# A change to a kernel

A Trainium2 kernel in raw Bass. Each change is traced through the code before it is run; then its result is given, and at the end why.

## The inputs

From the reference program:

~~~python
D_MODEL = 1024
BATCH = 1
SEQ = 1024
DEPTH = 1
N_META = 16
MIX_WIDTH = D_MODEL
MIX_A = MIX_WIDTH // 2
MIX_B = MIX_WIDTH - MIX_A
N_POOL_GROUPS = 4
POOL_GROUP_DIM = MIX_A // N_POOL_GROUPS
POOL_WINDOWS = (2, 4, 8, 16)
N_CONV_HEADS = 8
CONV_WIDTH = 3
MIX_IN = MIX_A + 3 * MIX_B
N_PEER_HEADS = 8
N_KEYS = 128
N_EXPERTS = N_KEYS * N_KEYS
D_QUERY = 256
D_QUERY_HALF = D_QUERY // 2
PEER_TOPK = 16
TOKEN_BLOCK = 128
EPS = 1e-6
kernel_name = "hymba_pool_shortconv_peer_layer"
_drawn_inputs = setup_inputs
def setup_inputs(seed: int = 0) -> dict:
    key = jax.random.key(seed)
    ks = jax.random.split(key, 16)
    f32 = jnp.float32
    nrm = lambda k, shape, scale: jax.random.normal(k, shape, f32) * scale
    gain = lambda k, shape: 1.0 + 0.02 * jax.random.normal(k, shape, f32)
    return {
        "x": jax.random.normal(ks[0], (BATCH, SEQ, D_MODEL), f32),
        "meta_tokens": nrm(ks[1], (N_META, D_MODEL), 1.0),
        "norm_mix_g": gain(ks[2], (DEPTH, D_MODEL)),
        "w_in": nrm(ks[3], (DEPTH, D_MODEL, MIX_IN), D_MODEL ** -0.5),
        "pool_w": nrm(ks[4], (DEPTH, N_POOL_GROUPS, POOL_GROUP_DIM, POOL_GROUP_DIM), POOL_GROUP_DIM ** -0.5),
        "pool_scale": 1.0 + 0.1 * jax.random.normal(ks[5], (DEPTH, MIX_A), f32),
        "conv_w": nrm(ks[6], (DEPTH, CONV_WIDTH, MIX_B), CONV_WIDTH ** -0.5),
        "norm_a_g": gain(ks[7], (DEPTH, MIX_A)),
        "norm_b_g": gain(ks[8], (DEPTH, MIX_B)),
        "w_out": nrm(ks[9], (DEPTH, MIX_WIDTH, D_MODEL), MIX_WIDTH ** -0.5),
        "norm_ffn_g": gain(ks[10], (DEPTH, D_MODEL)),
        "w_query": nrm(ks[11], (DEPTH, D_MODEL, N_PEER_HEADS * D_QUERY), D_MODEL ** -0.5),
        "sub_keys": nrm(ks[12], (DEPTH, N_PEER_HEADS, 2, N_KEYS, D_QUERY_HALF), D_QUERY_HALF ** -0.5),
        "expert_u": nrm(ks[13], (DEPTH, N_EXPERTS, D_MODEL), D_MODEL ** -0.5),
        "expert_v": nrm(ks[14], (DEPTH, N_EXPERTS, D_MODEL), 0.5),
        "norm_final_g": gain(ks[15], (D_MODEL,)),
    }
def setup_inputs(seed=0):
    import zlib
    import numpy as np
    out = dict(_drawn_inputs(seed))
    spreads = {}
    factors = {'meta_tokens': 2.734,
     'norm_a_g': 30.076,
     'norm_b_g': 31.472,
     'norm_final_g': 23.553,
     'norm_ffn_g': 16.868}
    for name, (base, spread) in spreads.items():
        noise = np.random.default_rng([zlib.crc32(name.encode()), seed]).standard_normal(out[name].shape)
        drawn = base * np.exp(spread * noise) if base else spread * noise
        out[name] = __import__('jax').numpy.asarray(drawn.astype(out[name].dtype))
    for name, factor in factors.items():
        out[name] = (out[name] * factor).astype(out[name].dtype)
    return out
~~~

## The kernel

This version passes the check below. Parts that the changes do not touch are left out, as marked.

~~~python
import concourse.bass as bass
from concourse import mybir
from concourse.alu_op_type import AluOpType as ALU
from contextlib import ExitStack
import numpy as np
FP32 = mybir.dt.float32
U32 = mybir.dt.uint32
BF16 = mybir.dt.bfloat16
ACT = mybir.ActivationFunctionType
AX = mybir.AxisListType
P = 128
D = 1024
KD = D // P
SEQ, META = 1024, 16
GW = 256
GT = GW // P
GRPS = SEQ // GW
COLS = GW + META
TILES = SEQ // P
NG = 4
HEADS, KEYS, TOPK = 8, 128, 16
HP = 2 * HEADS
HK = HEADS * TOPK
EPS = 1e-6
LOWEST = -3.0e38
BASE = (0, 256, 512, 768)
DENSE_TILES = 4
DT = DENSE_TILES * P
GATHERED = TILES - DENSE_TILES
GATHERED_RANK = {0: 0, 3: 1, 6: 2, 7: 3}
SCATTER_RANK = 1
DENSE_RANK = {2: 0, 4: 1, 5: 2}
TABLED = len(DENSE_RANK)
DENSE_PLACE = {SCATTER_RANK: 0, **{r: 1 + t for r, t in DENSE_RANK.items()}}
TILE = [BASE[r // GT] // P + r % GT for r in range(TILES)]
DENSE_TILE = [TILE[r] for r in DENSE_PLACE]
GATHERED_TILE = [TILE[r] for r in GATHERED_RANK]
DENSE_OF = [[r for r in DENSE_PLACE if r // GT == n] for n in range(GRPS)]
SUB = 2 * P
WSLOTS = 4
RING = 8
PAIRS = 4
CAND = 64
HOTS = 8
HOTBUFS = 3
BATCHES = TABLED * P // HOTS
CHUNK = 32
STAGES = 2
CHUNKS = DT // CHUNK
FIRST_CHUNK = P // CHUNK
TABLE_CHUNKS = CHUNKS - FIRST_CHUNK
ZEROED = 4
GJ = 4
HALF_GROUPS = KEYS // GJ
VJ = 8
GROUPS = KEYS // VJ
SUMS = 2 * DENSE_TILES
USLOTS = 4
GSLOTS = VJ + 2
EARLY = GSLOTS
BETWEEN = 6
ROUTES_AFTER = 3
AFTER_BATCH = [8 * x + 5 for x in range(BETWEEN)]
FILL = [[(f"conv{g}", 4.0) for g in range(4)] + [("gate", gate), ("y", y), ("outp", outp), ("query", query)]
        for gate, y, outp, query in ((0.0, 0.0, 0.0, 0.0), (4.0, 22.0, 10.0, 68.0), (4.0, 22.0, 10.0, 68.0), (0.0, 15.0, 0.0, 66.0))]
HOT_FILL = 1.0
DENSE_SPEED = 1.0
FIRST_FILL = 42.0
KEYS_ROWS = 3
def program(nc, hT, x_rows, w_all, sub_keys, pool_w, small, rows_g, expert_u, expert_v, uT, out):
    h2_d = nc.dram_tensor("h2_scratch", (TILES, P, D), FP32, kind="Internal").ap()
    xf_d = nc.dram_tensor("xf_scratch", (TILES, P, D), FP32, kind="Internal").ap()
    xfT_d = nc.dram_tensor("xfT_scratch", (P, KD, DT), FP32, kind="Internal").ap()
    g_d = nc.dram_tensor("gate_tables", (HALF_GROUPS, P, CHUNKS, GJ * CHUNK), FP32, kind="Internal").ap()
# ... lines 75 to 109 left out
    ROWS = [("u", 0), ("u", 1), ("v", 0), ("u", 2), ("v", 1), ("u", 3), ("v", 2), ("v", 3)]
    first_row = {s: HK * i for i, s in enumerate(ROWS)}
    LAST_ROW = HK * len(ROWS)
    ctx = ExitStack()
    with ctx:
        def sb(name, shape, dt=FP32):
            return ctx.enter_context(nc.sbuf_tensor(name, shape, dt))
        def sem(name):
            return ctx.enter_context(nc.semaphore(name))
        ARENA = 34528
        arena = sb("arena", [P, ARENA])
        def at(offset, *shape):
            n = int(np.prod(shape))
            assert offset + n <= ARENA, (offset, shape)
            v = arena[:, offset:offset + n]
            return v.rearrange("p (a b) -> p a b", a=shape[0]) if len(shape) == 2 else v
# ... lines 126 to 128 left out
        SQ = 12288 + 2 * KD * COLS
        sq, h2b = at(SQ, KD, COLS), at(SQ, GT, D)
        PROJ = SQ + KD * COLS
# ... lines 132 to 134 left out
        REST = PROJ + 20 * COLS + D
# ... lines 136 to 144 left out
        hots = at(12288, HOTBUFS * 2 * HOTS, KEYS).rearrange("p (c s t) j -> p c s t j", c=HOTBUFS, s=2)
        tables = at(18432, STAGES * KEYS, CHUNK).rearrange("p (c j) t -> p c j t", c=STAGES)
        routeT = at(26624, 3, TABLED * P)
# ... lines 148 to 165 left out
        ones = sb("ones", [P, P])
        iota = sb("iota", [P, KEYS])
# ... lines 168 to 191 left out
        psum = ctx.enter_context(nc.psum_tensor("pairs", [P, PAIRS, 1024], FP32))
# ... lines 193 to 236 left out
        exped = sem("exped")
        row_in = [sem(f"row_in{i}") for i in range(RING)]
        rows_used = sem("rows_used")
        gelu_done = sem("gelu_done")
        h3_ready = sem("h3_ready")
        root_done = sem("root_done")
        out_ready = sem("out_ready")
        out_kept = sem("out_kept")
        s_shifted = sem("s_shifted")
        s_exped = sem("s_exped")
        s_gates = sem("s_gates")
        zero_ready = sem("zero_ready")
        zeroed = sem("zeroed")
        scattered = sem("scattered")
        d_shifted = sem("d_shifted")
        d_exped = sem("d_exped")
        d_gates = sem("d_gates")
        turned = sem("turned")
        turned_out = sem("turned_out")
        hot_first = sem("hot_first")
        hot_gated = sem("hot_gated")
        table_full = sem("table_full")
        table_out = sem("table_out")
        table_kept = [sem(f"table_kept{i}") for i in range(STAGES)]
        first_kept = sem("first_kept")
        xfT_in = sem("xfT_in")
        u_in = [sem(f"u_in{i}") for i in range(USLOTS)]
        v_in = [sem(f"v_in{i}") for i in range(VJ)]
        g_in = [sem(f"g_in{i}") for i in range(2)]
        s_full = sem("s_full")
        act_ready = sem("act_ready")
        w_ready = sem("w_ready")
        o_full = sem("o_full")
        o_added = sem("o_added")
        d_h2_in = sem("d_h2_in")
        d_root = sem("d_root")
        d_out = sem("d_out")
        def full(step):
            return position[step] + 1
        def width(n):
            return COLS if n == 0 else GW
        def empty(step):
            return emptied_count[position[step]]
        def of_tile(d, t):
            return d[t, :, :]
        g_flat = g_d.rearrange("g p c n -> (g p c n)").unsqueeze(1)
        zeros = junk[:].rearrange("p a b -> p (a b)").bitcast(FP32)[:, 0:FIRST_CHUNK * GJ * CHUNK]
        LAST_STEP = len(steps)
        ACT_STEPS = evictor.count("act")
        COST = {"keys": 6.8, "cands": 1.4, "pairs": 6.2, "digits": 3.7, "pick": 5.4, "keep": 1.2, "spread": 1.5, "route": 1.0, "row": 1.35}
        PLACES_US = 10.0
        def ranking_of(r):
            return ([("keys", r, q) for q in range(4)] + [("cands", r, 0)] + [("pairs", r, q) for q in range(2)]
                    + [("digits", r, 0), ("pick", r, 0), ("keep", r, 0)])
        def ranking_of_two(r, keys):
            one, two = ranking_of(r), ranking_of(r + 1)
            return one[:8] + two[:keys] + one[8:] + two[keys:]
        plan, to_rank, ranked = {}, [], set()
        rows, since_digits = 0, 0.0
        def take(us):
            nonlocal rows, since_digits
            got, spent = [], 0.0
            since_digits += 100.0
            while spent < us:
                row_ready = rows < 2 * HK and list(GATHERED_RANK)[rows // HK] in ranked
                if to_rank and not (to_rank[0][0] == "pick" and since_digits < PLACES_US):
                    unit = to_rank.pop(0)
                elif row_ready:
# ... lines 305 to 316 left out
        TURN_US, QUERY_US = 17.0, 14.2
        def step_at(n, where, us):
            if where == "query":
                i = int((us - TURN_US) // QUERY_US)
                return ("query", n, min(i, 3)) if i >= 0 else ("turn", n, GT - 1)
            return {"conv0": ("bcv", n, 1), "conv1": ("bcv", n, 2), "conv2": ("bcv", n, 3), "conv3": ("bcv", n, 4),
                    "gate": ("bcv", n, 5), "y": ("pool", n, 0) if n < GRPS - 1 else ("turn", n, GT - 1), "outp": ("ynorm", n, 0)}[where]
# ... lines 324 to 375 left out
        for i, (unit, c) in enumerate(zip(late, cost)):
            if i == first_fill:
                order += items[:VJ]
                done = VJ
            if unit[0] == "pick" and held:
                order.append(held.pop())
            if unit[0] == "digits":
                held.append(unit)
            else:
                order.append(unit)
            if held and done + 2 < len(items) and all(k == "sum" for k, _, _ in items[done:done + 3]):
                order.append(held.pop())
            if i < first_fill:
                continue
            share = (c - cost[first_fill]) / (cost[-1] - cost[first_fill])
            until = min(len(items), VJ + int((len(items) - VJ) * share * DENSE_SPEED))
            order += items[done:until]
            done = until
        order += items[done:]
        for t in reversed(range(DENSE_TILES)):
            at_item = order.index(("sum", GROUPS - 1, min(2 * t + 3, SUMS - 1)))
            order.insert(at_item + 1, ("dense_out", t, 0))
        order.append(("finish", tail, 0))
        beside = {x: [] for x in range(KEYS)}
        x, early = 0, [t for t in range(2) if first_row["u", t] + HK <= rows]
        for kind, a, b in order:
            if kind == "gate":
                x = a
            elif kind == "row" and (a + 1) % HK == 0 and ROWS[a // HK][0] == "u":
                if early is None:
                    beside[x].append(("dots", ROWS[a // HK][1]))
                else:
                    early.append(ROWS[a // HK][1])
            elif kind == "digits":
                beside[x].append(("places", a))
            elif kind == "keys" and (a, b) == (TILES - 1, 3):
                beside[x] += [("exp", 0)] + [("dots", t) for t in early]
                early = None
            elif kind == "keep" and a == TILES - 1:
                beside[x].append(("exp", 1))
            elif kind == "total":
                beside[x].append(("root", a))
            elif kind == "finish":
                beside[x].append(("store", a))
            elif kind == "sum" and a == GROUPS - 1 and b % 2 == 1:
                beside[x].append(("dense_root", b // 2))
        block = ctx.enter_context(nc.Block())
        @block.sync
        def _(sp):
            def load_x(n):
                if n >= 2:
                    sp.wait_ge(pe_step, full(("query", n - 2, 3)))
                    if DENSE_OF[n - 2]:
                        sp.wait_ge(xfT_kept[n - 2], 16 * len(DENSE_OF[n - 2]))
                sp.dma_start(xnT[n % 2][:, :, 0:GW], hT[:, :, BASE[n] + META:BASE[n] + COLS]).then_inc(xT_loaded[n], 16)
            loads = [0]
            def load_w():
                k = loads[0]
                loads[0] += 1
                if k >= WSLOTS:
                    _, by, count = uses[k - WSLOTS]
                    sp.wait_ge(pe_step if by == "step" else w_freed, count)
                sp.dma_start(wslot[k % WSLOTS].rearrange("p k n -> p (k n)"), w_all[uses[k][0], :, :]).then_inc(w_loaded[k % WSLOTS], 16)
            for s in range(2):
                sp.dma_start(xnT[0][:, s * NG:(s + 1) * NG, :], hT[:, s * NG:(s + 1) * NG, BASE[0]:BASE[0] + COLS]).then_inc(x_first[s], 16)
# ... lines 441 to 447 left out
            for n in range(GRPS):
                for i in range(20 if n + 1 < GRPS else 18):
                    load_w()
                    if i == 0 and 2 <= n + 1 < GRPS:
                        load_x(n + 1)
            sp.wait_ge(pe_step, LAST_STEP)
            for n in range(GRPS):
                if DENSE_OF[n]:
                    sp.wait_ge(xfT_kept[n], 16 * len(DENSE_OF[n]))
            sp.dma_start(xfT, xfT_d).then_inc(xfT_in, 16)
            def load_u(x):
                if x >= USLOTS:
                    sp.wait_ge(s_full, x - USLOTS + 1)
                sp.dma_start(uslot[:, x % USLOTS, :], uT[x, :, :]).then_inc(u_in[x % USLOTS], 16)
            def load_v(g, j):
                if g > 0:
                    sp.wait_ge(o_full, g * SUMS)
                x = g * VJ + j
                sp.dma_start(vrows[:, j, :], v_rows[:, x * D:(x + 1) * D]).then_inc(v_in[j], 16)
            def load_gates(h):
                if h >= 2:
                    sp.wait_ge(w_ready, GJ * (h - 2) + GJ)
                sp.dma_start(gtab[h % 2].rearrange("p c j t -> p c (j t)"), g_d[h, :, :, :]).then_inc(g_in[h % 2], 16)
            for x in range(USLOTS):
                load_u(x)
            next_u = USLOTS
            for c in range(TABLE_CHUNKS):
                while next_u - USLOTS < BETWEEN and AFTER_BATCH[next_u - USLOTS] < (c + 1) * (CHUNK // HOTS):
                    load_u(next_u)
                    next_u += 1
                sp.wait_ge(table_out, (c + 1) * (CHUNK // 4))
                to, of = g_d[:, :, FIRST_CHUNK + c, :].rearrange("g p n -> p g n"), tables[:, c % STAGES].rearrange("p (g j) t -> p g (j t)", j=GJ)
                if c < TABLE_CHUNKS - 1:
                    sp.dma_start(to, of).then_inc(table_kept[c % STAGES], 16)
                else:
                    sp.dma_start(to[:, 0:2], of[:, 0:2]).then_inc(first_kept, 16)
                    sp.dma_start(to[:, 2:], of[:, 2:]).then_inc(table_kept[c % STAGES], 16)
            sp.wait_ge(table_full, 2 * BATCHES)
            for j in range(3):
                load_v(0, j)
            def stage_kept(c):
                sp.wait_ge(table_kept[c], 16 * ((TABLE_CHUNKS - 1 - c) // STAGES + 1))
            last_stage = (TABLE_CHUNKS - 1) % STAGES
            assert last_stage == STAGES - 1
            for c in range(last_stage):
                stage_kept(c)
            sp.wait_ge(first_kept, 16)
            sp.wait_ge(scattered, 16 * HK)
            load_gates(0)
            for j in range(3, VJ):
                load_v(0, j)
            stage_kept(last_stage)
            load_gates(1)
            for t in range(DENSE_TILES):
                sp.dma_start(sums[:, t, :], of_tile(h2_d, DENSE_TILE[t])).then_inc(d_h2_in, 16)
            while next_u < EARLY + USLOTS:
                load_u(next_u)
                next_u += 1
            pending = []
            for kind, a, b in dense:
                if kind == "tile":
                    if EARLY <= a < KEYS - USLOTS:
                        load_u(a + USLOTS)
                    if pending:
                        load_v(*pending.pop(0))
                    if a % GJ == 0 and 0 < a and a // GJ + 1 < HALF_GROUPS:
                        load_gates(a // GJ + 1)
                elif b == SUMS - 1 and a + 1 < GROUPS:
                    for j in range(3):
                        load_v(a + 1, j)
                    pending = [(a + 1, j) for j in range(3, VJ)]
            for t in range(DENSE_TILES):
                sp.wait_ge(d_out, t + 1)
                sp.dma_start(of_tile(out, DENSE_TILE[t]), sums[:, t, :]).then_inc(out_kept, 16)
        @block.gpsimd
        def _(pool):
            pool.wait_ge(const_dve, 1)
            nc.gpsimd.affine_select(out=ident[:], in_=ident[:], compare_op=ALU.is_equal, fill=0.0, base=0,
                                    pattern=[[-1, P]], channel_multiplier=1).then_inc(const_pool, 1)
            nc.gpsimd.iota(iota[:], [[1, KEYS]], base=0, channel_multiplier=0,
                           allow_small_or_imprecise_dtypes=True).then_inc(const_pool, 1)
            nc.gpsimd.iota(token_u[:, 0:1], [[0, 1]], base=0, channel_multiplier=1).then_inc(const_pool, 1)
            nc.gpsimd.memset(zeros, 0.0).then_inc(zero_ready, 1)
            head_after = [rows_by[1 if h < 3 else 2] + RING - 1 for h in range(HEADS)]
            def scatter(h):
                if h == 0:
                    pool.wait_ge(zeroed, 16 * ZEROED)
                    pool.wait_ge(s_gates, 1)
                else:
                    pool.wait_ge(scattered, 16 * TOPK * h)
                for k in range(h * TOPK, (h + 1) * TOPK):
                    nc.gpsimd.indirect_dma_start(out=g_flat, out_offset=bass.IndirectOffsetOnAxis(ap=place[:, k:k + 1], axis=0),
                                                 in_=gate[:, k:k + 1], in_offset=None, compute_op=ALU.add).then_inc(scattered, 16)
            def load_xf(t):
                rank = list(GATHERED_RANK)[t]
                pool.wait_ge(kept[rank % GT], 32 * (rank // GT + 1))
                if t >= 2:
                    pool.wait_ge(rows_used, first_row["u", t - 2] + HK)
                pool.dma_start(xf[:, t % 2, :], of_tile(xf_d, GATHERED_TILE[t])).then_inc(xf_in[t % 2], 16)
            for i, (table, t) in enumerate(ROWS):
                if table == "u":
                    load_xf(t)
                    if t == 2:
                        pool.wait_ge(routed, GATHERED)
                        pool.dma_start(g_final, rows_g[:, D:2 * D]).then_inc(g_final_in, 16)
                    pool.wait_ge(routed, t + 1)
                else:
                    if t == 0:
                        pool.wait_ge(keyed, 4 * TILES)
                    else:
                        pool.wait_ge(rows_used, first_row["v", t - 1] + 1)
                    pool.dma_start(h2, of_tile(h2_d, GATHERED_TILE[t])).then_inc(h2_in, 16)
                for k in range(HK):
                    r = HK * i + k
                    if r >= RING:
                        pool.wait_ge(rows_used, r - RING + 1)
                    nc.gpsimd.indirect_dma_start(out=ring[:, r % RING, :], out_offset=None, in_=expert_u if table == "u" else expert_v,
                                                 in_offset=bass.IndirectOffsetOnAxis(ap=idx[:, t, k:k + 1], axis=0)).then_inc(row_in[r % RING], 16)
                    for h in range(HEADS):
                        if head_after[h] == r:
                            scatter(h)
        @block.tensor
        def _(pe):
            pe.wait_ge(const_dve, 2)
            pe.wait_ge(const_pool, 2)
            used = [0]
            def next_w():
                k = used[0]
                used[0] += 1
                pe.wait_ge(w_loaded[k % WSLOTS], 16 * (k // WSLOTS) + 16)
                return wslot[k % WSLOTS]
            def chunk(out_, w, c, xn):
                for k in range(KD):
                    last = nc.tensor.matmul(out_, w[:, k, c * P:(c + 1) * P], xn[:, k, :], start=(k == 0), stop=(k == KD - 1))
                return last
            for s, (kind, n, i) in enumerate(steps):
                pair = psum[:, s % PAIRS, :]
                if s >= PAIRS:
                    pe.wait_ge(emptied[evictor[s - PAIRS]], emptied_count[s - PAIRS])
                if kind == "sumsq":
                    parts = KD if n == 0 else 2
                    for k in range(parts):
                        if n == 0 and k % NG == 0:
                            pe.wait_ge(x_squared, 2 if k else 1)
                        elif n > 0 and k == 0:
                            pe.wait_ge(x_added, n)
                        last = nc.tensor.matmul(pair[:, 0:width(n)], ones[:], sq[:, k, 0:width(n)], start=(k == 0), stop=(k == parts - 1))
                elif kind == "pa":
                    if i % 2 == 0:
                        w = next_w()
                    for k in range(KD):
                        if i == 0:
                            pe.wait_ge(xn_ready, KD * n + k + 1)
                        last = nc.tensor.matmul(pair[:, 0:width(n)], w[:, k, i % 2 * P:(i % 2 + 1) * P], xnT[n % 2][:, k, 0:width(n)],
                                                start=(k == 0), stop=(k == KD - 1))
# ... lines 603 to 606 left out
                elif kind == "pool":
                    if n == 0:
                        pe.wait_ge(const_in, 48)
                    for g in range(NG):
                        pe.wait_ge(pooled, n * NG + g + 1)
                        last = nc.tensor.matmul(pair[:, g * GW:(g + 1) * GW], poolw[:, g, :], yT[:, g, :], start=True, stop=True)
                elif kind == "ynorm":
                    pe.wait_ge(y_added, n + 1)
                    for c in range(2):
                        last = nc.tensor.matmul(pair[:, c * GW:(c + 1) * GW], ones[:], sq[:, c * NG, 0:GW], start=True, stop=True)
                elif kind == "outp":
# ... lines 618 to 620 left out
                    for q in range(2):
                        for k in range(NG):
                            if t == 0 and q == 0:
                                pe.wait_ge(y_ready, KD * n + NG * half + k + 1)
                            last = nc.tensor.matmul(pair[:, q * 512:(q + 1) * 512], yT[:, NG * (1 - half) + k, t * P:(t + 1) * P],
                                                    w_out[q].rearrange("p k n -> p (k n)")[:, k * 512:(k + 1) * 512],
                                                    start=(k == 0), stop=(k == NG - 1))
                elif kind == "turn":
                    pe.wait_ge(xf_ready, n * GT + i + 1)
                    for k in range(KD):
                        last = nc.tensor.transpose(pair[:, k * P:(k + 1) * P], xfb[:, i, k * P:(k + 1) * P], ident[:])
                elif kind == "query":
                    if i == 0:
                        pe.wait_ge(act_emptied, empty(("turn", n, GT - 1)))
                    for c in range(4):
                        if c % 2 == 0:
# ... lines 637 to 640 left out
                elif kind == "route":
                    pe.wait_ge(d_gates, 1)
                    for m in range(3):
                        last = nc.tensor.transpose(pair[:, m * P:(m + 1) * P], route[:, m, 0, :], ident[:])
                elif kind == "score":
                    if i == 0:
                        pe.wait_ge(act_emptied, empty(("query", n, 3)))
                    t, m = i // 2, i % 2
                    for c in range(HEADS):
                        hp = m * HEADS + c
                        q = projb[:, hp, META + t * P:META + (t + 1) * P] if hp < 12 else abuf[n % 2][:, hp - 12, t * P:(t + 1) * P]
                        last = nc.tensor.matmul(pair[:, c * KEYS:(c + 1) * KEYS], q, skT[:, hp * KEYS:(hp + 1) * KEYS], start=True, stop=True)
                last.then_inc(pe_step, 1)
            pe.wait_ge(act_emptied, ACT_STEPS)
            def turn_routes(t):
                for m in range(3):
                    last = nc.tensor.transpose(bank[4 + t][:, m * P:(m + 1) * P], route[:, m, t, :], ident[:])
                last.then_inc(turned, 1)
            def score_tile(x):
                pe.wait_ge(u_in[x % USLOTS], 16 * (x // USLOTS) + 16)
                if x >= 4:
                    pe.wait_ge(act_ready, x - 3)
                for k in range(KD):
                    last = nc.tensor.matmul(score_bank[x], uslot[:, x % USLOTS, k * P:(k + 1) * P], xfT[:, k, :],
                                            start=(k == 0), stop=(k == KD - 1))
                last.then_inc(s_full, 1)
            for b in range(BATCHES):
                c = b % HOTBUFS
                pe.wait_ge(hot_gated, b + 1)
                if b % 2 == 1:
                    pe.wait_ge(hot_first, b // 2 + 1)
                for m in range(2):
                    if 2 * b + m >= 4:
                        pe.wait_ge(table_out, 2 * b + m - 3)
                    for q in range(4):
                        last = nc.tensor.matmul(g_bank[(2 * b + m) % 4][:, q * KEYS:(q + 1) * KEYS], hots[:, c, 0, 4 * m + q, :],
                                                hots[:, c, 1, 4 * m + q, :], start=True, stop=True)
                    last.then_inc(table_full, 1)
                if b == ROUTES_AFTER:
                    pe.wait_ge(d_gates, 2)
                    for t in range(1, TABLED):
                        turn_routes(t)
                if b in AFTER_BATCH:
                    x = AFTER_BATCH.index(b)
                    if x == 0:
                        pe.wait_ge(xfT_in, 16)
                        pe.wait_ge(turned_out, TABLED - 1)
                    score_tile(x)
            for x in range(BETWEEN, EARLY):
                score_tile(x)
            pe.wait_ge(table_out, 2 * BATCHES)
            for kind, a, n in dense:
                if kind == "tile":
                    if a >= EARLY:
                        score_tile(a)
                else:
                    g, t, half = a, n // 2, n % 2
                    if g == 0 and n == 0:
                        pe.wait_ge(act_ready, EARLY)
                    if g * SUMS + n >= 4:
                        pe.wait_ge(o_added, g * SUMS + n - 3)
                    for j in range(VJ):
                        x = g * VJ + j
                        if n == 0:
                            pe.wait_ge(v_in[j], 16 * g + 16)
                            pe.wait_ge(w_ready, x + 1)
                        last = nc.tensor.matmul(o_bank[n % 4], gated[:, x % GSLOTS, t * P:(t + 1) * P], vrows[:, j, half * 512:(half + 1) * 512],
                                                start=(j == 0), stop=(j == VJ - 1))
                    last.then_inc(o_full, 1)
        @block.scalar
        def _(act):
            act.wait_ge(const_dve, 3)
            def square_x(n):
                act.wait_ge(xT_loaded[n], 16)
                if n >= 2:
                    for t in range(GT):
                        act.wait_ge(kept[t], 32 * (n - 1))
                nc.scalar.activation(sq[:, :, 0:GW], xnT[n % 2][:, :, 0:GW], ACT.Square).then_inc(x_squared, 1)
            def load_xt(n, t):
                if t == 0:
                    act.wait_ge(conv_done, NG * n + NG)
                elif n > 0:
                    act.wait_ge(dve_emptied, empty(("outp", n - 1, GT - 1)))
                act.dma_start(xt[t], of_tile(x_rows, BASE[n] // P + t)).then_inc(xt_loaded[t], 16)
            def spread_after(step):
                if step == exp_after:
                    act.wait_ge(s_shifted, 1)
                    nc.scalar.activation(gate[:], gate[:], ACT.Exp).then_inc(s_exped, 1)
            def pick_places(r):
                act.wait_ge(digits_ready, r + 1)
                if r == 0:
                    act.wait_ge(place16_ready, 1)
                for a in range(TOPK):
                    last = nc.scalar.activation(pick_hot[:, a], digit[:].rearrange("p h s k -> p k (h s)"),
                                                ACT.Square, scale=32.0, bias=place16[:, a:a + 1])
                last.then_inc(hot_ready, 1)
            def picked_after(step):
                for r in picks_after.get(step, ()):
                    pick_places(r)
# ... lines 740 to 744 left out
            for kind, n, i in steps:
                if kind == "outp":
                    if i >= GT:
# ... lines 748 to 750 left out
                        act.drain()
                        nc.scalar.activation(col[:, 5 + t:6 + t], col[:, 1 + t:2 + t], ACT.Sqrt, bias=eps, scale=1.0 / D).then_inc(std_ready, 1)
                    spread_after((kind, n, i))
                    picked_after((kind, n, i))
                    continue
                if kind == "ynorm":
                    act.wait_ge(y_summed, n + 1)
                    nc.scalar.activation(ycol[:, 1, :], ycol[:, 0, :], ACT.Sqrt, bias=eps, scale=1.0 / (NG * P)).then_inc(y_root, 1)
                    picked_after((kind, n, i))
                    continue
# ... lines 761 to 769 left out
                if kind == "pool":
# ... lines 771 to 775 left out
                    for g in range(NG):
                        act.wait_ge(conv_done, NG * n + g + 1)
                        nc.scalar.activation(yT[:, NG + g, :], projb[:, 2 * g + 1, 0:GW], ACT.Copy, scale=g_ab[:, NG + g:NG + g + 1]).then_inc(y_ready, 1)
                act.wait_ge(pe_step, full((kind, n, i)))
                pair = psum[:, position[kind, n, i] % PAIRS, :]
                halves = pair.rearrange("p (c t) -> p c t", c=2)[:, :, 0:width(n)]
                if kind == "sumsq":
                    if n > 0:
                        act.wait_ge(xn_ready, KD * n)
                    nc.scalar.activation(std[:, 0:width(n)], pair[:, 0:width(n)], ACT.Sqrt, bias=eps, scale=1.0 / D).then_inc(act_emptied, 1)
                elif kind == "pa":
                    if n > 0 and i == 0:
# ... lines 788 to 792 left out
                elif kind == "pool":
                    for g in range(NG):
                        nc.scalar.activation(yT[:, g, :], pair[:, g * GW:(g + 1) * GW], ACT.Copy, scale=g_pool[:, g:g + 1]).then_inc(y_ready, 1)
                    for g in range(NG):
                        last = nc.scalar.activation(sq[:, g, 0:GW], pair[:, g * GW:(g + 1) * GW], ACT.Square, scale=pscale[:, g:g + 1])
# ... lines 798 to 803 left out
                elif kind == "query":
                    to = projb[:, 4 * i:4 * i + 4, META:COLS] if i < 3 else abuf[n % 2][:, :, 0:GW]
                    nc.scalar.activation(to, pair.rearrange("p (c t) -> p c t", c=4), ACT.Copy).then_inc(act_emptied, 1)
                    for rank in DENSE_OF[n] if i == 0 else ():
                        t = rank % GT
# ... lines 809 to 811 left out
                elif kind == "route":
                    nc.scalar.activation(routeT[:, :, 0:P], pair[:, 0:3 * P].rearrange("p (m k) -> p m k", m=3), ACT.Copy).then_inc(act_emptied, 1)
                elif kind == "score":
                    nc.scalar.activation(scores[i // 2][:, (i % 2) * D:(i % 2 + 1) * D], pair, ACT.Copy).then_inc(act_emptied, 1)
                spread_after((kind, n, i))
                picked_after((kind, n, i))
                if (kind, n, i) == ("query", GRPS - 1, 1):
                    act.wait_ge(d_shifted, TABLED - 1)
                    nc.scalar.activation(route[:, 2, 0:TABLED - 1, :], route[:, 2, 0:TABLED - 1, :], ACT.Exp).then_inc(d_exped, 1)
                if kind == "bcv" and n == 0 and i < ZEROED:
                    g = HALF_GROUPS // ZEROED
                    act.wait_ge(zero_ready, 1)
                    act.dma_start(g_d[i * g:(i + 1) * g, :, 0:FIRST_CHUNK, :].rearrange("g p c n -> p g (c n)"),
                                  zeros.unsqueeze(1).to_broadcast([P, g, FIRST_CHUNK * GJ * CHUNK])).then_inc(zeroed, 16)
            for n in range(GRPS):
                if DENSE_OF[n]:
                    act.wait_ge(xfT_kept[n], 16 * len(DENSE_OF[n]))
            for t in range(GT):
                act.wait_ge(kept[t], 32 * GRPS)
            def turn_out(t):
                act.wait_ge(turned, t)
                nc.scalar.activation(routeT[:, :, t * P:(t + 1) * P], bank[4 + t][:, 0:3 * P].rearrange("p (m k) -> p m k", m=3), ACT.Copy).then_inc(turned_out, 1)
            def first_hots(b):
                c = b % HOTBUFS
                if b >= HOTBUFS:
                    act.wait_ge(table_full, 2 * (b - HOTBUFS) + 2)
                for t in range(HOTS):
                    nc.scalar.activation(hots[:, c, 0, t, :], iota[:], ACT.Square, scale=-1.0, bias=routeT[:, 0, b * HOTS + t:b * HOTS + t + 1])
                act.drain()
                nc.scalar.activation(hots[:, c, 0], hots[:, c, 0], ACT.Relu, scale=-4.0, bias=ones[:, 0:1]).then_inc(hot_first, 1)
            def gelu_tile(x):
                if x >= GSLOTS:
                    act.wait_ge(o_full, SUMS * ((x - GSLOTS) // VJ + 1))
                act.wait_ge(s_full, x + 1)
                nc.scalar.activation(gated[:, x % GSLOTS, :], score_bank[x], ACT.Gelu).then_inc(act_ready, 1)
            first_hots(1)
            act.wait_ge(d_shifted, TABLED)
            nc.scalar.activation(route[:, 2, TABLED - 1, :], route[:, 2, TABLED - 1, :], ACT.Exp).then_inc(d_exped, 1)
            for b in range(BATCHES):
                if b - 1 in AFTER_BATCH:
                    gelu_tile(AFTER_BATCH.index(b - 1))
                if b % 2 == 1 and b + 2 < BATCHES:
                    first_hots(b + 2)
                for m in range(2):
                    n = 2 * b + m
                    c, q = n // (CHUNK // 4), n % (CHUNK // 4)
                    if q == 0 and c >= STAGES:
                        act.wait_ge(table_kept[c % STAGES], 16 * (c // STAGES))
                    act.wait_ge(table_full, n + 1)
                    nc.scalar.activation(tables[:, c % STAGES, :, 4 * q:4 * q + 4],
                                         g_bank[n % 4].rearrange("p (t j) -> p j t", t=4), ACT.Copy).then_inc(table_out, 1)
                if b == ROUTES_AFTER:
                    for t in range(1, TABLED):
                        turn_out(t)
                    act.drain()
            for x in range(KEYS):
                if x >= BETWEEN:
                    gelu_tile(x)
                for kind, t in beside[x]:
                    if kind == "places":
# ... lines 872 to 881 left out
                    elif kind == "root":
                        act.wait_ge(h3_ready, t + 1)
                        nc.scalar.activation(junk_a, accs[t][:, 0, :], ACT.Square, accum_out=col[:, 9:10])
                        act.drain()
                        nc.scalar.activation(col[:, 10:11], col[:, 9:10], ACT.Sqrt, bias=eps, scale=1.0 / D).then_inc(root_done, 1)
                    elif kind == "store":
                        act.wait_ge(out_ready, t + 1)
                        act.dma_start(of_tile(out, GATHERED_TILE[t]), accs[t][:, 1, :]).then_inc(out_kept, 16)
                    elif kind == "dense_root":
                        act.wait_ge(o_added, SUMS * (GROUPS - 1) + 2 * t + 2)
                        nc.scalar.activation(junk_a, sums[:, t, :], ACT.Square, accum_out=col[:, 1 + t:2 + t])
                        act.drain()
                        nc.scalar.activation(col[:, 5 + t:6 + t], col[:, 1 + t:2 + t], ACT.Sqrt, bias=eps, scale=1.0 / D).then_inc(d_root, 1)
            act.wait_ge(out_kept, 16 * TILES)
        @block.vector
        def _(dve):
            nc.vector.memset(ident[:], 1.0).then_inc(const_dve, 1)
            nc.vector.memset(ones[:], 1.0).then_inc(const_dve, 1)
            nc.vector.memset(eps, EPS).then_inc(const_dve, 1)
            def act_has(kind, n, i):
                dve.wait_ge(act_emptied, empty((kind, n, i)))
# ... lines 903 to 922 left out
            def candidates(r):
                sums_of = cand[:].rearrange("p (h c) -> p h c", c=CAND)
                both = tops_of[r][:].rearrange("p (h s) k -> p h s k", s=2)
                one, two = both[:, :, 0, :], both[:, :, 1, :]
                for start, a, na, nb in ((0, 0, 1, 16), (16, 1, 3, 8), (40, 4, 4, 4), (56, 8, 8, 1)):
                    shape = [P, HEADS, na, nb]
                    nc.vector.tensor_tensor(sums_of[:, :, start:start + na * nb].rearrange("p h (a b) -> p h a b", a=na),
                                            one[:, :, a:a + na].unsqueeze(3).to_broadcast(shape),
                                            two[:, :, 0:nb].unsqueeze(2).to_broadcast(shape), ALU.add)
                dve.drain()
# ... lines 933 to 972 left out
            def pick(r):
                dve.wait_ge(hot_ready, r + 1)
                nc.vector.tensor_tensor(pick_hot, topf[:].unsqueeze(2).to_broadcast([P, TOPK, TOPK, HP]), pick_hot, ALU.subtract)
                dve.drain()
                n = TOPK // 2
                while n > 1:
                    nc.vector.tensor_tensor(pick_hot[:, 0:n], pick_hot[:, 0:n], pick_hot[:, n:2 * n], ALU.max)
                    dve.drain()
                    n //= 2
                one, two = (pick_hot[:, a].rearrange("p k (h s) -> p k h s", s=2) for a in range(2))
                nc.vector.tensor_tensor(half_i[:].rearrange("p s (h k) -> p k h s", h=HEADS), one, two, ALU.max)
                dve.drain()
# ... lines 985 to 1010 left out
            def gathered_row(r):
                (table, t), k, slot = ROWS[r // HK], r % HK, r % RING
                row = ring[:, slot, :]
                dve.wait_ge(row_in[slot], 16 * (r // RING) + 16)
                if r >= 2:
                    dve.wait_ge(rows_used, r - 1)
# ... lines 1017 to 1029 left out
                if k == 1:
                    nc.vector.tensor_scalar(to[:, 1, :], row, weight[:, 1:2], None, ALU.mult).then_inc(rows_used, 1)
                else:
                    nc.vector.scalar_tensor_tensor(out=to[:, k % 2, :], in0=row, scalar=weight[:, k:k + 1], in1=h2 if k == 0 else to[:, k % 2, :],
                                                   op0=ALU.mult, op1=ALU.add).then_inc(rows_used, 1)
            def normalise(e, groups):
                nc.vector.tensor_reduce(gsum[:, 0, 0:groups], e, AX.X, ALU.add)
                dve.drain()
                nc.vector.reciprocal(gsum[:, 1, 0:groups], gsum[:, 0, 0:groups])
                dve.drain()
                return nc.vector.tensor_tensor(e, e, gsum[:, 1, 0:groups].unsqueeze(2).to_broadcast([P, groups, TOPK]), ALU.mult)
# ... lines 1041 to 1098 left out
            def fill(n, where):
                for u in plan[n, where]:
                    unit(*u)
            def norm_x(n):
                act_has("sumsq", n, 0)
                r = std[:, 0:width(n)]
                nc.vector.reciprocal(r, r)
                dve.drain()
                for k in range(KD):
                    x = xnT[n % 2][:, k, 0:width(n)]
                    nc.vector.scalar_tensor_tensor(out=x, in0=x, scalar=g_mix[:, k:k + 1],
                                                   in1=r, op0=ALU.mult, op1=ALU.mult).then_inc(xn_ready, 1)
# ... lines 1111 to 1140 left out
            def add_x(n):
                dve.wait_ge(x_squared, n + 2)
                nc.vector.tensor_tensor(sq[:, 0:4, 0:GW], sq[:, 0:4, 0:GW], sq[:, 4:8, 0:GW], ALU.add)
                dve.drain()
                nc.vector.tensor_tensor(sq[:, 0:2, 0:GW], sq[:, 0:2, 0:GW], sq[:, 2:4, 0:GW], ALU.add).then_inc(x_added, 1)
            def conv_gate(n, g):
                act_has("bcv", n, 4 + g // 2)
                v = projb[:, 2 * g + 1, 0:GW]
                nc.vector.tensor_tensor(v, v, projb[:, 8 + g, META:COLS], ALU.mult).then_inc(conv_done, 1)
            def add_y(n):
                dve.wait_ge(squares, n + 1)
                s = sq.rearrange("p (c k) t -> p c k t", c=2)[:, :, :, 0:GW]
                for c in range(2):
                    nc.vector.tensor_tensor(s[:, c, 0:2], s[:, c, 0:2], s[:, c, 2:4], ALU.add)
                dve.drain()
                nc.vector.tensor_tensor(s[:, :, 0], s[:, :, 0], s[:, :, 1], ALU.add).then_inc(y_added, 1)
            def roots_y(n):
                step = ("ynorm", n, 0)
                pair = psum[:, position[step] % PAIRS, :]
                dve.wait_ge(pe_step, full(step))
                for i in range(2 * GT):
                    over = tA[:, 0:2 * P] if i < GT else tB[:, 0:2 * P]
                    last = nc.vector.tensor_tensor_reduce(out=over[:, i % GT * P:(i % GT + 1) * P], in0=pair[:, i * P:(i + 1) * P], in1=ident[:],
                                                          scale=1.0, scalar=0.0, op0=ALU.mult, op1=ALU.add, accum_out=ycol[:, 0, i:i + 1])
                last.then_inc(y_summed, 1)
# ... lines 1166 to 1179 left out
            def norm_h(n, t):
                dve.wait_ge(std_ready, GT * n + t + 1)
                nc.vector.reciprocal(col[:, 11 + t:12 + t], col[:, 5 + t:6 + t])
                dve.drain()
                if n > 0:
                    dve.wait_ge(kept[t], 32 * n)
                    dve.wait_ge(pe_step, full(("turn", n - 1, t)))
                nc.vector.scalar_tensor_tensor(out=xfb[:, t, :], in0=h2b[:, t, :], scalar=col[:, 11 + t:12 + t],
                                               in1=g_ffn, op0=ALU.mult, op1=ALU.mult).then_inc(xf_ready, 1)
# ... lines 1189 to 1191 left out
            dve.wait_ge(const_pool, 2)
            nc.vector.tensor_scalar(place16[:], iota[:, 0:TOPK], -32.0, None, ALU.mult).then_inc(place16_ready, 1)
            dve.wait_ge(const_pool, 3)
            nc.vector.tensor_scalar(token_u[:, 1:2], token_u[:, 0:1], 5, None, ALU.logical_shift_right)
# ... lines 1196 to 1198 left out
            for n in range(GRPS):
# ... lines 1200 to 1202 left out
                for g in range(NG):
                    fill(n, f"conv{g}")
                    conv(n, g)
                    if g == 2 and n + 1 < GRPS:
                        add_x(n + 1)
                if n + 1 < GRPS:
# ... lines 1209 to 1227 left out
            for b in range(BATCHES):
                c = b % HOTBUFS
                if b == 0:
                    act_has("route", GRPS - 1, 0)
                    dve.wait_ge(pe_step, full(("query", GRPS - 2, 3)))
                    for n in range(GRPS):
                        if DENSE_OF[n]:
                            dve.wait_ge(xfT_kept[n], 16 * len(DENSE_OF[n]))
                elif b == 1:
                    dve.wait_ge(pe_step, full(("query", GRPS - 1, 3)))
                elif b == 2:
                    dve.wait_ge(act_emptied, ACT_STEPS)
                    for t in range(GT):
                        dve.wait_ge(kept[t], 32 * GRPS)
                elif b % (P // HOTS) == 0:
                    dve.wait_ge(turned_out, b // (P // HOTS))
                if b >= HOTBUFS:
                    dve.wait_ge(table_full, 2 * (b - HOTBUFS) + 2)
                if b % 2 == 0:
                    nc.vector.tensor_tensor(hots[:, c, 0], iota[:].unsqueeze(1).to_broadcast([P, HOTS, KEYS]),
                                            routeT[:, 0, b * HOTS:(b + 1) * HOTS].unsqueeze(2).to_broadcast([P, HOTS, KEYS]), ALU.is_equal)
                for t in range(HOTS):
                    k = b * HOTS + t
                    last = nc.vector.tensor_scalar(hots[:, c, 1, t, :], iota[:], routeT[:, 1, k:k + 1], routeT[:, 2, k:k + 1], ALU.is_equal, ALU.mult)
                last.then_inc(hot_gated, 1)
                if b == ROUTES_AFTER - 1:
                    dve.wait_ge(d_exped, 2)
                    normalise(route[:, 2, 1:TABLED, :].rearrange("p t (h k) -> p (t h) k", h=HEADS), (TABLED - 1) * HEADS).then_inc(d_gates, 1)
                fill("hots", b)
            for u in order:
                unit(*u)
def kernel(x, meta_tokens, norm_mix_g, w_in, pool_w, pool_scale, conv_w, norm_a_g, norm_b_g, w_out, norm_ffn_g,
           w_query, sub_keys, expert_u, expert_v, norm_final_g):
    import concourse.bacc as bacc
    from concourse.bass_utils import run_bass_kernel_spmd
    a = lambda v: np.asarray(v)
    tiles_first = lambda w: np.ascontiguousarray(w.reshape(KD, P, -1).transpose(1, 0, 2))
# ... lines 1265 to 1268 left out
    small = np.concatenate([per_partition(a(norm_mix_g)[0]), per_partition(a(pool_scale)[0]),
                            per_partition(a(conv_w)[0].reshape(-1)), per_partition(a(norm_a_g)[0]),
                            per_partition(a(norm_b_g)[0])], axis=1)
    rows_g = np.concatenate([a(norm_ffn_g)[0], a(norm_final_g)])[None, :].repeat(P, axis=0)
    chunks = [0, 1, 2, 3, 8, 12, 9, 13, 10, 14, 11, 15, 4, 5, 6, 7]
    w_in_by_use = a(w_in)[0].reshape(D, 16, P)[:, chunks, :].reshape(D, 16 * P)
# ... lines 1275 to 1290 left out
    args = [nc.dram_tensor(n, v.shape, mybir.dt.from_np(v.dtype), kind="ExternalInput").ap() for n, v in arrays.items()]
    result = nc.dram_tensor("out", (TILES, P, D), FP32, kind="ExternalOutput").ap()
# ... lines 1293 to 1296 left out
~~~

## The check

Each version is built for the chip and then run in the instruction-level simulator with its race detector on. The run must end, and the outputs must be finite and agree with the reference within bounds. A version can fail by a data race, a semaphore race, a deadlock, NaN or inf, wrong values, a read of memory that it has not written, or a refusal by the build. The simulator fills memory that was never written with NaN and refuses most reads of bytes that still belong to an earlier tile. The race detector takes semaphore waits and drains, with what follows from them, as order. Queue order serves between TensorE's matmuls and transposes, except in the row-tile case below; on another engine it does not order a compute instruction's write after an earlier compute instruction's read, whatever the distance. It also counts as data races, when nothing orders them, two engines on one PSUM bank and 32-partition quadrant, reads included; two matmuls from different row tiles of one tiling mode into one bank and quadrant; and two Pool instructions in which different Q7 cores both read or both write the same 16 partitions, the cores being counted from each operand's start partition. A wait on an engine's compute instruction covers its earlier compute instructions. Most reads of SBUF or PSUM bytes last written under another tensor's name are refused, padding included.

## Change 1, to the kernel above

~~~diff
--- before.py
+++ after.py
@@ -253,12 +253,14 @@
         d_gates = sem("d_gates")
         turned = sem("turned")
         turned_out = sem("turned_out")
-        hot_first = sem("hot_first")
+        hot_act = sem("hot_act")
+        hot_pool = sem("hot_pool")
         hot_gated = sem("hot_gated")
         table_full = sem("table_full")
         table_out = sem("table_out")
         table_kept = [sem(f"table_kept{i}") for i in range(STAGES)]
         first_kept = sem("first_kept")
+        next_kept = sem("next_kept")
         xfT_in = sem("xfT_in")
         u_in = [sem(f"u_in{i}") for i in range(USLOTS)]
         v_in = [sem(f"v_in{i}") for i in range(VJ)]
@@ -419,6 +421,12 @@
                 beside[x].append(("store", a))
             elif kind == "sum" and a == GROUPS - 1 and b % 2 == 1:
                 beside[x].append(("dense_root", b // 2))
+        BY_ACT = [b for b in range(BATCHES) if b == 1 or b % 4 == 2]
+        BY_POOL = [b for b in range(BATCHES) if b % 2 == 1 and b > 1]
+        rows_then = [rows + sum(len(plan["hots", c]) for c in range(b + 1)) - sum(len(plan["hots", c]) for c in range(BATCHES)) for b in range(BATCHES)]
+        hots_before = {}
+        for b in BY_POOL:
+            hots_before.setdefault(rows_then[b - 3] + RING, []).append(b)
         block = ctx.enter_context(nc.Block())
         @block.sync
         def _(sp):
@@ -481,7 +489,8 @@
                     sp.dma_start(to, of).then_inc(table_kept[c % STAGES], 16)
                 else:
                     sp.dma_start(to[:, 0:2], of[:, 0:2]).then_inc(first_kept, 16)
-                    sp.dma_start(to[:, 2:], of[:, 2:]).then_inc(table_kept[c % STAGES], 16)
+                    sp.dma_start(to[:, 2:HALF_GROUPS // 2], of[:, 2:HALF_GROUPS // 2]).then_inc(next_kept, 16)
+                    sp.dma_start(to[:, HALF_GROUPS // 2:], of[:, HALF_GROUPS // 2:]).then_inc(table_kept[c % STAGES], 16)
             sp.wait_ge(table_full, 2 * BATCHES)
             for j in range(3):
                 load_v(0, j)
@@ -496,8 +505,9 @@
             load_gates(0)
             for j in range(3, VJ):
                 load_v(0, j)
+            sp.wait_ge(next_kept, 16)
+            load_gates(1)
             stage_kept(last_stage)
-            load_gates(1)
             for t in range(DENSE_TILES):
                 sp.dma_start(sums[:, t, :], of_tile(h2_d, DENSE_TILE[t])).then_inc(d_h2_in, 16)
             while next_u < EARLY + USLOTS:
@@ -544,6 +554,15 @@
                 if t >= 2:
                     pool.wait_ge(rows_used, first_row["u", t - 2] + HK)
                 pool.dma_start(xf[:, t % 2, :], of_tile(xf_d, GATHERED_TILE[t])).then_inc(xf_in[t % 2], 16)
+            def first_hots(b):
+                c = b % HOTBUFS
+                pool.wait_ge(table_full, 2 * (b - HOTBUFS) + 2)
+                if b // (P // HOTS) > 0:
+                    pool.wait_ge(turned_out, b // (P // HOTS))
+                for t in range(HOTS):
+                    k = b * HOTS + t
+                    last = nc.gpsimd.tensor_scalar(hots[:, c, 0, t, :], iota[:], routeT[:, 0, k:k + 1], None, ALU.is_equal)
+                last.then_inc(hot_pool, 1)
             for i, (table, t) in enumerate(ROWS):
                 if table == "u":
                     load_xf(t)
@@ -559,6 +578,8 @@
                     pool.dma_start(h2, of_tile(h2_d, GATHERED_TILE[t])).then_inc(h2_in, 16)
                 for k in range(HK):
                     r = HK * i + k
+                    for b in hots_before.get(r, ()):
+                        first_hots(b)
                     if r >= RING:
                         pool.wait_ge(rows_used, r - RING + 1)
                     nc.gpsimd.indirect_dma_start(out=ring[:, r % RING, :], out_offset=None, in_=expert_u if table == "u" else expert_v,
@@ -667,8 +688,10 @@
             for b in range(BATCHES):
                 c = b % HOTBUFS
                 pe.wait_ge(hot_gated, b + 1)
-                if b % 2 == 1:
-                    pe.wait_ge(hot_first, b // 2 + 1)
+                if b in BY_ACT:
+                    pe.wait_ge(hot_act, BY_ACT.index(b) + 1)
+                elif b in BY_POOL:
+                    pe.wait_ge(hot_pool, BY_POOL.index(b) + 1)
                 for m in range(2):
                     if 2 * b + m >= 4:
                         pe.wait_ge(table_out, 2 * b + m - 3)
@@ -838,7 +861,7 @@
                 for t in range(HOTS):
                     nc.scalar.activation(hots[:, c, 0, t, :], iota[:], ACT.Square, scale=-1.0, bias=routeT[:, 0, b * HOTS + t:b * HOTS + t + 1])
                 act.drain()
-                nc.scalar.activation(hots[:, c, 0], hots[:, c, 0], ACT.Relu, scale=-4.0, bias=ones[:, 0:1]).then_inc(hot_first, 1)
+                nc.scalar.activation(hots[:, c, 0], hots[:, c, 0], ACT.Relu, scale=-4.0, bias=ones[:, 0:1]).then_inc(hot_act, 1)
             def gelu_tile(x):
                 if x >= GSLOTS:
                     act.wait_ge(o_full, SUMS * ((x - GSLOTS) // VJ + 1))
@@ -850,7 +873,7 @@
             for b in range(BATCHES):
                 if b - 1 in AFTER_BATCH:
                     gelu_tile(AFTER_BATCH.index(b - 1))
-                if b % 2 == 1 and b + 2 < BATCHES:
+                if b + 2 in BY_ACT:
                     first_hots(b + 2)
                 for m in range(2):
                     n = 2 * b + m
@@ -1243,7 +1266,7 @@
                     dve.wait_ge(turned_out, b // (P // HOTS))
                 if b >= HOTBUFS:
                     dve.wait_ge(table_full, 2 * (b - HOTBUFS) + 2)
-                if b % 2 == 0:
+                if b % 4 == 0:
                     nc.vector.tensor_tensor(hots[:, c, 0], iota[:].unsqueeze(1).to_broadcast([P, HOTS, KEYS]),
                                             routeT[:, 0, b * HOTS:(b + 1) * HOTS].unsqueeze(2).to_broadcast([P, HOTS, KEYS]), ALU.is_equal)
                 for t in range(HOTS):
~~~

### Trace

1. The hunks, in order.
 - Semaphores: `hot_first` becomes `hot_act` and `hot_pool`; `next_kept` is new.
 - Build-time lists: `BY_ACT`, `BY_POOL`, `rows_then`, `hots_before`.
 - SP: the last chunk's table store is cut at groups 2 and 16; `load_gates(1)` moves above `stage_kept(last_stage)`.
 - Pool: `first_hots(b)` writes `hots[:, c, 0]` from `iota` and `routeT`, called before chosen rows.
 - PE: waits on `hot_act` or `hot_pool` by batch.
 - ACT: increments `hot_act`; calls `first_hots(b + 2)` if `b + 2 in BY_ACT`.
 - DVE: writes the first half only for `b % 4 == 0`.

2. Does each batch have exactly one writer of its first half? BATCHES = 3*128/8 = 48. ACT has 1, 2, 6, 10, ..., 46 (13 batches). Pool has 3, 5, ..., 47 (23). DVE has 0, 4, ..., 44 (12). The sum is 48 with no overlap. ACT's calls are `first_hots(1)`, then iteration 0 for batch 2, iteration 4 for 6, iteration 44 for 46, in list order, so `BY_ACT.index(b) + 1` matches. Each owner has its own semaphore, so no wait can be met by another engine's increment.

3. Batch 2's first half passes from DVE to ACT. DVE's waits at `b == 2` (`act_emptied` at ACT_STEPS, `kept`) used to guard it; is ACT covered?
 - Slot 2's first half is arena words 16384 to 17408: the tail of `xnT[1]` (if `xnT` fills the 4352 words below SQ = 16640, as SQ's formula suggests) and the start of `sq`/`h2b`.
 - Before `first_hots(1)` ACT waits all `xfT_kept` and `kept[t]` at 32*GRPS, so the stores are finished.
 - PE's query reads of `xnT` end before ACT's `pe_step` wait for query 3. `sq` in group 3 goes ACT, `squares`, DVE, PE ynorm, then `y_summed`, which ACT awaits. DVE's `h2b` read in `norm_h` signals `xf_ready`, PE turns it, and ACT later waits on a later PE step. ACT's own work before `std_ready` returns through that chain.
 - The batch's `routeT` columns 16 to 23 lie in the part that the route step wrote, as batch 1's do; PE's later waits on `act_emptied` and ACT's on `pe_step` order them. This closes on the printed lines.

4. Slot reuse. `first_hots(6)` on ACT writes slot 0 after `table_full >= 8`: PE has finished batch 3, which itself needed `hot_pool` 1. Pool's batch 3 writes slot 0 after `table_full >= 2`, so batch 0's matmuls and DVE's writes are done. Batch 5, slot 2, waits 6; batch 47, slot 2, waits 90 and follows batch 44. DVE's batch 4, slot 1, waits 4, so ACT's batch 1 has been read. Every prior writer is ordered through PE, which waited for it. The second halves are untouched.

5. Pool's reads. `iota` was written by Pool, but DVE waits `const_pool` and the chain DVE, `hot_gated`, PE, `table_full` returns to Pool. The same chain carries ACT's first `routeT` columns, since DVE waits `act_has("route", ...)` at batch 0. Batch 17 reads column 136 onwards and waits `turned_out >= 1`; batch 33 waits 2. Batch 15 ends at column 127, so it needs none. ACT's batch 18 follows its own `turn_out` and the `act.drain()` at iteration 3.

6. Pool legality. All operands are SBUF FP32 with a [P, 1] scalar, and the call has the form DVE uses for `tensor_scalar`. The Trainium skill's GPSIMD page says consecutive Pool instructions are no barrier between Q7 cores; here every operand starts at partition 0, so each core stays on its own partitions, and the eight writes are disjoint. Does one increment on the last cover the eight? The check's rule that a wait on a compute instruction covers earlier compute instructions of the engine closes it.

7. Can Pool's wait close a cycle? Batch b sits before row `rows_then[b - 3] + RING`. With R = `rows_then[b - 3]`, Pool has already issued rows 0 to R + 7. PE's batch b-3 needs DVE to pass fills up to b-4, whose rows lie below R, so they have been issued. It also needs earlier Pool batches, which stand earlier in Pool's stream. If some hots unit is not a row, `rows_then` only falls, moving the call earlier; would that starve DVE?

8. Earlier placement could make Pool wait for batch b-3 before issuing rows which DVE must consume first. The formula subtracts units after b from the final `rows`; a non-row unit after b makes the figure too small by one. RING gives eight rows of slack. With `HOT_FILL = 1.0` against 1.35 for a row, each batch takes at most about one unit; the left-out part of `take` hides the exact mix. Ranks 0 to 5 appear to be mostly ranked in the fills, so rows are the natural unit here. This part of the argument remains dependent on unseen lines, and no printed line breaks it.

9. Does a call land behind another Pool wait? Row 256 starts table v and waits `keyed >= 4 * TILES`, which is met only after the hots. Fill time in groups 1 to 3 is about 337 us, ranking six tiles costs about 308, and the hots add at most about 48 units, so rows end well below 248. No call reaches row 256.

10. From the other side: DVE at batch 6 needs `table_full` 8, so Pool's batch 3. Its row position requires only `rows_used` up to `rows_then[0]`, which DVE reaches by the end of fill 0. The same holds for 47, where PE waits `hot_pool` 23. The scatter's waits are on DMAs and earlier gates, so they add no back edge. ACT at iteration 44 waits `table_full` 88, which its eviction of batch 43 already needed.

11. The stores. TABLE_CHUNKS = 16 - 4 = 12; stage 1 holds chunks 1, 3, ..., 11. The last is now 0:2 on `first_kept`, 2:16 on `next_kept`, 16:32 on `table_kept[1]`, whose total stays 16*6 = 96. For chunk 11 ACT waits `table_kept[1] >= 80`, and SP's `table_out` wait carries that, so chunks 1 to 9 are in DRAM. Chunks on stage 0 are awaited, and `scattered` covers the first four. `g_d[1]` needs groups 0:2 of chunk 11 only: closed by `first_kept`.

12. What does `load_gates(1)` overwrite? The layout of `gtab` is left out. One `gtab` is 16*4*32 = 2048 words. Stage 1 begins at 18432 + 4096 = 22528, and groups 0 to 15 occupy exactly 2048 words from there. If `gtab[1]` occupies that half, `first_kept` and `next_kept` protect it; the cut fits that, though the address is not printed. `load_gates(2)` and the `sums` loads still follow `stage_kept(last_stage)`.

13. Later reuse. `load_v` waits `table_full >= 96`, and PE's batch 47 waited for Pool, so Pool's `routeT` reads and `hots` writes precede it. The later score tiles follow the batch loop in PE's queue.

14. Values: `is_equal` on Pool gives the same 0 or 1 as DVE, and ACT's square-and-relu form is exact for integers. The riskiest new access is Pool's write into `hots[:, c, 0]`, closed by `pool.wait_ge(table_full, 2 * (b - HOTBUFS) + 2)`; what remains open is the left-out `gtab` offset and the hots plan. The forecast is a pass.

Verdict before the run: it passes the check (chance of passing: 80 in 100).

### Result

The version passed the check. It also gave the right result on a Trainium2 chip.

## Why change 1 passed

A near version failed with a semaphore race:

~~~text
SemaphoreRace: SP (I-274) waits for semaphore $182 first_kept >= 16, which can be met by SP (I-265) (incremented it to 16) and also by SP (I-266) (incremented it to 32): on hardware the wait may pass after either.
~~~

From that version to this one:

~~~diff
--- before.py
+++ after.py
@@ -261,4 +261,5 @@
         table_kept = [sem(f"table_kept{i}") for i in range(STAGES)]
         first_kept = sem("first_kept")
+        next_kept = sem("next_kept")
         xfT_in = sem("xfT_in")
         u_in = [sem(f"u_in{i}") for i in range(USLOTS)]
@@ -489,5 +490,5 @@
                 else:
                     sp.dma_start(to[:, 0:2], of[:, 0:2]).then_inc(first_kept, 16)
-                    sp.dma_start(to[:, 2:HALF_GROUPS // 2], of[:, 2:HALF_GROUPS // 2]).then_inc(first_kept, 16)
+                    sp.dma_start(to[:, 2:HALF_GROUPS // 2], of[:, 2:HALF_GROUPS // 2]).then_inc(next_kept, 16)
                     sp.dma_start(to[:, HALF_GROUPS // 2:], of[:, HALF_GROUPS // 2:]).then_inc(table_kept[c % STAGES], 16)
             sp.wait_ge(table_full, 2 * BATCHES)
@@ -505,5 +506,5 @@
             for j in range(3, VJ):
                 load_v(0, j)
-            sp.wait_ge(first_kept, 32)
+            sp.wait_ge(next_kept, 16)
             load_gates(1)
             stage_kept(last_stage)
~~~

The easiest place to break was the last chunk's store, now three DMAs. `load_gates(0)` reads `g_d[0]`, which lies in groups 0:2, so of the three it must wait for that store. It waits for no other of them: `first_kept` receives only the 0:2 store's 16, and `next_kept` only that of groups 2:16.

The near version put both increments on `first_kept` and waited first for 16, then for 32. Its message says the wait for 16 "can be met by SP (I-265) (incremented it to 16) and also by SP (I-266) (incremented it to 32)". The message gives no source lines, but only the 0:2 and 2:16 stores increment `first_kept`, in that order, and its only wait for 16 stands before `load_gates(0)`. The wait for 32 needed both stores and is not named.

The deciding rule is in the message and agrees with the Trainium skill's DMA page: DMAs of one issuing engine need not complete in order, and two in flight sharing a semaphore can fill each other's count. Passing 16 early would let `load_gates(0)` read group 0 before its last chunk has landed; no chip run of the near version is shown.

Another new access, Pool's write in `first_hots`, is held by `pool.wait_ge(table_full, 2 * (b - HOTBUFS) + 2)`. PE raises that count only after reading the slot's earlier batch, and PE waits on `hot_pool` before using the new one.

The trace in hindsight. The forecast was right. Step 11 decided it: it gave 0:2 to `first_kept`, 2:16 to `next_kept` and 16:32 to `table_kept[1]`, total 96, and closed the read of `g_d[1]` with `first_kept`; step 12 tied the overwrite by `load_gates(1)` to the first two waits. Neither spelled out why the two stores need separate semaphores; step 2 made that point for the hot semaphores.

Step 8 rested on the left-out part of `take`, step 9 on an estimate of rows, and step 12 on the unprinted address of `gtab`. The run settles that no deadlock came from Pool's placement and that no race was found on the `gtab` overwrite; the row count and address themselves stay unshown.

To carry over. When one DMA store is split so that loads can start after a part of it, check that each part waited for separately has its own semaphore, unless the later parts' increments are ordered after that wait or after the increments it counts, because otherwise a partial count on a shared one does not tell which DMA has landed.
